# A change to a kernel

A Trainium2 kernel in raw Bass. Each change is traced through the code before it is run; then its result is given, and at the end why.

## The inputs

From the reference program:

~~~python
D_MODEL = 1024
BATCH = 1
SEQ = 512
DEPTH = 2
GRID_W = 64
CTX_LEN = 256
ATTN_HEADS = 4
ATTN_HEAD_DIM = 64
ATTN_V_DIM = 2 * ATTN_HEAD_DIM
ATTN_WIDTH = ATTN_HEADS * ATTN_V_DIM
QK_WIDTH = ATTN_HEADS * 2 * ATTN_HEAD_DIM
POOL_WINDOWS = (2, 4, 8, 16)
POOL_WIDTH = D_MODEL // 4
POOL_GROUP = POOL_WIDTH // len(POOL_WINDOWS)
CONV_WIDTH = D_MODEL // 4
CONV_KERNEL = 31
CONV_PAD = CONV_KERNEL // 2
MIX_WIDTH = ATTN_WIDTH + POOL_WIDTH + CONV_WIDTH
IN_WIDTH = 2 * QK_WIDTH + ATTN_WIDTH + POOL_WIDTH + 2 * CONV_WIDTH
SPLITS = (QK_WIDTH, 2 * QK_WIDTH, 2 * QK_WIDTH + ATTN_WIDTH,
          2 * QK_WIDTH + ATTN_WIDTH + POOL_WIDTH,
          2 * QK_WIDTH + ATTN_WIDTH + POOL_WIDTH + CONV_WIDTH)
FFN_HIDDEN = ((8 * D_MODEL + 3 * 256 - 1) // (3 * 256)) * 256
ROPE_THETA = 10000.0
EPS = 1e-6
BLOCK_Q = 128
DEPTH_2 = 1
V_HEAD_DIM = 128
QK_NOPE_DIM = 128
QK_ROPE_DIM = 64
Q_LORA_RANK = 256
KV_LORA_RANK = 256
MLA_HEADS = D_MODEL // (2 * V_HEAD_DIM)
def setup_inputs(seed=0):
    out = dict(first_inputs(seed))
    for name, value in second_inputs(seed + 1).items():
        if name != "x":
            out[name + "_2"] = value
    return out
def setup_inputs(seed=0):
    import zlib
    import numpy as np
    out = dict(_drawn_inputs(seed))
    spreads = {}
    factors = {'b_mod': 3.061,
     'norm1_g': 8.0,
     'q_norm_g': 8.0,
     'k_norm_g': 8.0,
     'lambda_q1': 6.71,
     'lambda_k1': 8.0,
     'lambda_q2': 27.064,
     'lambda_k2': 2.846,
     'subln_g': 46.277,
     'pool_scale': 8.0,
     'conv_dw_b': 64.0,
     'conv_ln_g': 64.0,
     'conv_ln_b': 64.0,
     'norm2_g': 6.446,
     'ctx_2': 6.376,
     'c_ctx_2': 2.701,
     'b_mod_2': 2.929,
     'g_norm_mix_2': 4.187,
     'g_norm_ffn_2': 16.298,
     'g_q_norm_2': 24.841,
     'w_uq_2': 3.503,
     'g_kv_norm_2': 24.499,
     'lb_fwd_2': 8.0,
     'lb_bwd_2': 8.0,
     'g_hgrn_norm_2': 44.445}
    for name, (base, spread) in spreads.items():
        noise = np.random.default_rng([zlib.crc32(name.encode()), seed]).standard_normal(out[name].shape)
        drawn = base * np.exp(spread * noise) if base else spread * noise
        out[name] = __import__('jax').numpy.asarray(drawn.astype(out[name].dtype))
    for name, factor in factors.items():
        out[name] = (out[name] * factor).astype(out[name].dtype)
    return out
~~~

## The kernel

This version passes the check below. Parts that the changes do not touch are left out, as marked.

~~~python
import math
from contextlib import ExitStack
import numpy as np
import concourse.bass as bass
from concourse import mybir
F32 = mybir.dt.float32
F32R = mybir.dt.float32r
I32 = mybir.dt.int32
ALU = mybir.AluOpType
ACT = mybir.ActivationFunctionType
AXX = mybir.AxisListType.X
P = 128
# ... lines 13 to 42 left out
def constants():
    c = np.zeros((P, C_N), np.float32)
    i = np.arange(P)
    c[:, C_ID:C_ID + P] = np.eye(P)
    c[:, C_ONE:C_ONE + P] = 1.0
    c[:, C_BLK:C_BLK + P] = i[:, None] // DH == i[None] // DH
    c[:, C_SWA:C_SWA + P] = i[:, None] == (i[None] ^ 1)
    c[:, C_SWB:C_SWB + P] = i[:, None] == (i[None] ^ 16)
    same = i[:, None] // CHUNK == i[None] // CHUNK
    c[:, C_MF:C_MF + P] = same & (i[:, None] <= i[None])
    c[:, C_MB:C_MB + P] = same & (i[:, None] >= i[None])
    for t in range(2):
        for half in range(2):
            w = WINDOWS[2 * t + half]
            rows = slice(64 * half, 64 * half + 64)
            c[rows, C_INVI + t] = np.float32(1.0 / w)
            left = [min(w, j + w - w // 2) for j in range(WPAD)]
            right = [min(w, WPAD - j + w // 2) for j in range(WPAD)]
            c[rows, C_INVE + 16 * t:C_INVE + 16 * t + 16] = (w / np.array(left + right)).astype(np.float32)
    c[:, C_EPS] = EPS
    c[:, C_EPS + 1] = 64 * EPS
    tok = np.arange(LAT)
    row, col = (tok // GRID_W).astype(np.float32), (tok % GRID_W).astype(np.float32)
    freq = (THETA ** (-np.arange(0, 32, 2, dtype=np.float32) / 32)).astype(np.float32)
    ang = np.concatenate([row[:, None] * freq, col[:, None] * freq], 1).astype(np.float32).T
    cos, sin = np.cos(ang), np.sin(ang)
    rot_a = np.zeros((P, 2, TOK), np.float32)
    rot_b = np.zeros((P, 2, TOK), np.float32)
    rot_a[:, 0, LAT:] = 1.0
    rot_b[:, 0, LAT:] = 1.0
    rot_a[:, 0, :LAT] = cos[i % 64 // 2]
    rot_a[:, 1, :LAT] = sin[i % 64 // 2] * np.where(i % 2 == 0, -1, 1)[:, None]
    j = i % 64
    rot_b[:, 0, :LAT] = cos[16 * (j // 32) + j % 16]
    rot_b[:, 1, :LAT] = sin[16 * (j // 32) + j % 16] * np.where(j % 32 < 16, -1, 1)[:, None]
    return c, rot_a, rot_b
EARLY = 7 * 256
PIECE = 512
AT_CQ, AT_CKV, AT_KPE, AT_HQ, AT_HI, AT_HG, AT_FF, AT_FB = 0, 256, 512, 576, 1088, 1600, 2112, 2624
LAST_IN = []
for half in (0, 256):
    LAST_IN += [[(at + half, 256)] for at in (AT_FF, AT_FB, AT_HQ, AT_HI)]
LAST_IN += [[(AT_CQ, 256)], [(AT_CKV, 256)], [(AT_KPE, 64), (AT_KPE, 64)], [(AT_HG, 128)], [(AT_HG + 128, 128)], [(AT_HG + 256, 256)]]
B_CQ, B_CKV, B_KPE, B_HG = 8, 9, 10, 11
LAST_PIECES = [3, 3, 2, 3, 3, 3, 2, 3, 2, 3, 2, 1, 1, 2]
def program(nc, a, out, layers=3):
    n_in = (10, 10, 14)
    base_in, base_out, base_ffn = [], [], []
    n = 0
    for l in range(3):
        base_in.append(n)
        base_out.append(n + n_in[l])
        base_ffn.append(n + n_in[l] + 4)
        n += n_in[l] + 4 + HID // P + 4 * len(GROUPS)
    blocks_used = n if layers == 3 else base_in[layers]
    tok_all = (TOK, LAT, LAT)
    parts = [[(0, LAT), (LAT, CTX)] if t == TOK else [(0, LAT)] for t in tok_all]
    units = []
    for l in range(3):
        us = []
        for h in range(HEADS):
            if l == 2:
                us += [dict(h=h, q=q * P, i=q, last=q == 3, k0=0, nk=TOK, g0=0, gw=LAT) for q in range(4)]
                continue
            us += [dict(h=h, q=q * P, i=q % 2, last=q % 2 == 1, k0=0, nk=TOK, g0=q // 2 * 2 * P, gw=2 * P)
                   for q in range(4)]
            if l == 0:
                us += [dict(h=h, q=LAT + q * P, i=q, last=q == 1, k0=LAT, nk=CTX, g0=LAT, gw=CTX) for q in range(2)]
        units.append(us)
    unit_base = [0, len(units[0]), len(units[0]) + len(units[1])]
    comps = (2, 2, 1)
    comp_base = [0, 2 * unit_base[1], 2 * unit_base[2]]
    pv_base = [0, 12, 20]
    mods_first = [(0, j) for j in range(8)]
    blocks_of_ffn = sum(GROUPS) + 4 * len(GROUPS)
    pair_in_block, pair_order = {}, []
    def place(pairs, blocks):
        for m, n in zip(pairs, blocks):
            pair_in_block[n] = m
            pair_order.append(m)
# ... lines 123 to 132 stand in the diff
    LO_AFTER_TAP = {(0, 9): 3, (0, 18): 4, (0, 30): 5, (1, 8): 7}
    def pair_both(m):
        return m[0] == 0 or m[1] < 4
    pair_ops = [0]
    for m in pair_order:
        pair_ops.append(pair_ops[-1] + (2 * KD if pair_both(m) else KD))
    def pairs_saved(m):
        return len(mods_first) + 2 * (pair_at[m] + 1)
    w_mod = [a["w_mod"][0], a["w_mod"][1], a["w_mod_2"][0]]
    b_mod = [a["b_mod"][0], a["b_mod"][1], a["b_mod_2"][0]]
    w_in = [a["w_in"][0], a["w_in"][1], a["w_in_2"][0]]
    w_out = [a["w_out"][0], a["w_out"][1], a["w_out_2"][0]]
    w_gate = [a["w_ffn_in"][0][:, 0:HID], a["w_ffn_in"][1][:, 0:HID], a["w_gate_2"][0]]
    w_up = [a["w_ffn_in"][0][:, HID:2 * HID], a["w_ffn_in"][1][:, HID:2 * HID], a["w_up_2"][0]]
    w_down = [a["w_ffn_out"][0], a["w_ffn_out"][1], a["w_down_2"][0]]
    def in_pieces(l, b):
        if l < 2:
            if b < 2:
                return [(1792 + 128 * b, 128), (2048 + 128 * b, 128)]
            if b < 4:
                return [(1536 + 128 * (b - 2), 128)]
            return [(256 * (b - 4), 256)]
        return LAST_IN[b]
    def in_width(l, b):
        return sum(w for _, w in in_pieces(l, b))
    ctx = ExitStack()
    with ctx:
        def sb(name, shape, dt=F32, scope=ctx):
            return scope.enter_context(nc.sbuf_tensor(name, shape, dt))
        def sem(name):
            return ctx.enter_context(nc.semaphore(name))
        const = sb("const", [P, C_N])
        rot = sb("rot", [P, 2, TOK])
        col_a = sb("col_a", [P, A_ROWS])
        col_b = sb("col_b", [P, P])
        col_c = sb("col_c", [64, 8])
        cond = sb("cond", [P, 2, KD, 2])
        lam = sb("lam", [P, 2])
        lam_exp = sb("lam_exp", [P, 4])
        lam_prod = sb("lam_prod", [64, 4])
        gsub = sb("gsub", [P, 2])
        modc = sb("modc", [P, 2, 48, 2])
        gscale = sb("gscale", [P, KD, 2])
        mod_bias = sb("mod_bias", [P, 2, 256])
        mod_ctx = sb("mod_ctx", [P, 2, 256])
        mod_row = mod_ctx[0:2, :, :]
        n_root = sb("n_root", [P, 6 * TOK // P])
        small = sb("small", [P, 2, 8])
        sums = sb("sums", [P, HEADS * TOK // P])
        sums_eps = sb("sums_eps", [P, HEADS * TOK // P])
        x = sb("x", [P, KD, TOK])
        raw = sb("raw", [P, 2, 2048])
        w_hi = sb("w_hi", [P, 2, 2048], F32R)
        w_lo = sb("w_lo", [P, 2, 2048], F32R)
        pool_wt = sb("pool_wt", [P, 2, P])
        mod_w = sb("mod_w", [P, 2, 2048])
        with ExitStack() as s:
            early_hi = sb("early_hi", [P, EARLY], F32R, s)
            early_lo = sb("early_lo", [P, EARLY], F32R, s)
        with ExitStack() as s:
            g_high = sb("g_high", [P, 3584], F32, s)
        with ExitStack() as s:
            qk_sq = sb("qk_sq", [P, 2, TOK], F32, s)
            qk_swap = sb("qk_swap", [P, 2, 2, LAT], F32, s)
        sq_hi = sb("sq_hi", [P, 2, TOK], F32R)
        swap_hi = sb("swap_hi", [P, 4 * LAT], F32R)
        qk_root = sb("qk_root", [P, 2 * HEADS, TOK // P, 2])
        lb = sb("lb", [P, 2, 2, HEADS])
        with ExitStack() as s:
            k_nope = sb("k_nope", [P, HEADS, TOK], F32, s)
            q_nope = sb("q_nope", [P, HEADS, LAT], F32, s)
            q_rope = sb("q_rope", [P, 2, LAT], F32, s)
        with ExitStack() as s:
            win_s = sb("win_s", [P, 2, POOL_W], F32, s)
            win_t = sb("win_t", [P, 2, POOL_W], F32, s)
            far_hi = sb("far_hi", [P, 3 * TOK + CTX], F32R, s)
        h_hi = sb("h_hi", [P, KD, TOK], F32R)
        with ExitStack() as s:
            probs = sb("probs", [P, 2, 2, TOK], F32, s)
            probs_t = sb("probs_t", [P, TOK // P, LAT], F32, s)
# ... lines 213 to 288 left out
        ps = ctx.enter_context(nc.psum_tensor("ps", [P, 4096], F32))
# ... lines 290 to 300 left out
        mod_saved, mod_mul, bias_clear, att_pair = sem("mod_saved"), sem("mod_mul"), sem("bias_clear"), sem("att_pair")
# ... lines 302 to 341 left out
        def ffn_blocks(l):
            b, g0 = base_ffn[l], 0
# ... lines 344 to 350 left out
            return mod_w[:, ring, 0:256]
        IN_MOD_AT, ATT_MOD_AT, MOD_AT = 3840, 0, 1792
        def pair_columns(n):
            return IN_MOD_AT if n in in_blocks else 2048 * (n % 2) + MOD_AT
        def CTX2_AT(n, half):
            return 2048 * (n % 2) + 1024 * half + 512
        in_blocks = {base_in[l] + b for l in range(2) for b in range(10)}
        def pair_out(copy, m, at):
            l, p = m
            if pair_both(m):
                ins = copy(modc[:, l % 2, 4 * p:4 * p + 4, :], ps[:, at:at + 8].rearrange("p (e c) -> p e c", c=2))
            else:
                ins = copy(modc[:, l % 2, 4 * p:4 * p + 4, 0:1], ps[:, at:at + 4].unsqueeze(2))
            ins.then_inc(mod_saved, 2)
        def turned_pair(n):
            m = pair_in_block.get(n)
            return m is not None and (base_ffn[0] <= n < base_in[1] and not pair_both(m) or base_ffn[1] <= n)
        def turn_columns(n, ring, i):
            return 2048 * (n % 2) + 1024 * ring + (768 if n < base_in[1] else 512) + P * i
        def pair_save(copy, n):
            if turned_pair(n):
                (l, p), first = pair_in_block[n], turn_columns(n, 0, 0) % 1024
                chains = 2 if pair_both((l, p)) else 1
                to = modc[:, l % 2, 4 * p:4 * p + 4, 0:chains].rearrange("p (r e) c -> p r e c", r=2)
                frm = ps[:, 2048 * (n % 2):2048 * (n % 2) + 2048].rearrange("p (r x) -> p r x", r=2)
                frm = frm[:, :, first:first + 2 * chains * P].rearrange("p r (e c q) -> p r e c q", e=2, c=chains)
                for ring in range(2):
                    ins = nc.vector.tensor_reduce(to[:, ring, :, :], frm[:, ring, :, :, :], AXX, ALU.add)
                ins.then_inc(mod_saved, 2)
            elif n in pair_in_block:
                pair_out(copy, pair_in_block[n], pair_columns(n))
        def in_at(s, t, t0):
            return 1536 * s + (1024 + 256 * t if t0 else 512 * t)
        qk_ring = [qk_sq[:, :, :]] * 3 + [v_nat[:, 0:3, :].rearrange("p a b -> p (a b)").rearrange("p (s t) -> p s t", t=TOK)]
        early_blocks = [n for l in range(3) for n in ([base_in[l] + 1] if l else []) + [base_ffn[l] + 1]]
        NORM_ADDED = 5
        def freed(n):
            return n // 2 - (n_in[2] // 2 if n >= base_out[2] else 0)
        def early_floats(n):
            return min(EARLY, block_floats(n))
        def early_number(n):
            return sum(block_floats(m) > EARLY for m in early_blocks if m <= n)
        def f_base(l, g0):
            return l * (HID // P) + g0
        ED = 2 * HEADS
        vec_dmas = 14 + 3 + 2 + 1 + 4 + 4
        XT_STEPS = 12
        q_scale = 1.0 / math.sqrt(192)
        @block.sync
        def _(sp):
            sp.dma_start(const[:, :], a["const"]).then_inc(const_in, 16)
            sp.dma_start(x_in[:, 0:4, :], a["x"][0].rearrange("(t p) d -> p t d", p=P)).then_inc(x_in_done, 16)
            sp.dma_start(x_in[:, 4:6, :], a["ctx"][0].rearrange("(t p) d -> p t d", p=P)).then_inc(x_in_done, 16)
            def load_first_mod(i):
                if i >= 4:
                    sp.wait_ge(mod_sum, i - 3)
                sp.dma_start(first_w[i % 4].rearrange("p (k n) -> p k n", n=256),
                             w_mod[0][:, 256 * i:256 * i + 256].rearrange("(k p) n -> p k n", p=P)
                             ).then_inc(first_landed[i % 4], 16)
            def load_pair(m):
                l, p = m
                i = pair_at[m]
                if i == 0:
                    sp.wait_ge(mod_sum, len(mods_first))
                else:
                    sp.wait_ge(mod_saved, pairs_saved(pair_order[i - 1]))
                for ring in range(2):
                    cols = slice(512 * p + 256 * ring, 512 * p + 256 * ring + 256)
                    sp.dma_start(mod_w[:, ring, :].rearrange("p (k n) -> p k n", n=256),
                                 w_mod[l][:, cols].rearrange("(k p) n -> p k n", p=P)).then_inc(mod_landed, 16)
                cols = slice(512 * p, 512 * p + 512)
                sp.dma_start(mod_bias[0:1, :, :], b_mod[l][cols].rearrange("(o s n) -> o s n", o=1, s=2)
                             ).then_inc(mod_landed, 16)
            load_after = {}
            for q, m in zip(pair_order[:-1], pair_order[1:]):
                blocks = [n for n, pair in pair_in_block.items() if pair == q]
                if blocks:
                    load_after.setdefault(blocks[0] + 3, []).append(m)
            load_after.setdefault(base_in[0] + 3, []).append(pair_order[0])
            load_after[base_in[0] + 7] = load_after.pop(base_in[0] + 8)
# ... lines 431 to 439 stand in the diff
                    load_pair(m)
            def load_swap(l, j):
                n = base_in[l] + 4 + j
                sp.wait_ge(psum_free[n % 2], n // 2 + 1)
                if l or j >= 2:
                    sp.wait_ge(p_rot, 4 * l + j - 1 if j >= 2 else 4 * l)
                for odd in range(2):
                    sp.dma_start(qk_swap[odd:P:2, j % 2, :, :], qk[1 - odd:P:2, 2 * j:2 * j + 2, 0:LAT]
                                 ).then_inc(p_swap[j % 2], 16)
            def load_in(l, b):
                n = base_in[l] + b
                s = n % 2
                if n >= 2:
                    sp.wait_ge(lo_ready, n - 1)
                w = in_width(l, b)
                to = raw[:, s, 0:KD * w].rearrange("p (k n) -> p k n", n=w)
                pieces = in_pieces(l, b)
                at = 0
                for first, width in pieces:
                    src = w_in[l][:, first:first + width].rearrange("(k p) n -> p k n", p=P)
                    if len(pieces) == 2:
                        sp.dma_start(to[:, :, at:at + width], src).then_inc(w_landed[s], 16)
                    else:
                        sp.dma_start(to[:, 0:4, :], src[:, 0:4, :]).then_inc(w_landed[s], 16)
                        sp.dma_start(to[:, 4:8, :], src[:, 4:8, :]).then_inc(w_landed[s], 16)
                    at += width
            def load_cols(n, s, weights, cols, k):
                sp.wait_ge(lo_ready, n - 1)
                to = raw[:, s, 0:k * 256].rearrange("p (k n) -> p k n", n=256)
                src = weights[:, cols].rearrange("(k p) n -> p k n", p=P)
                sp.dma_start(to[:, 0:k // 2, :], src[:, 0:k // 2, :]).then_inc(w_landed[s], 16)
                sp.dma_start(to[:, k // 2:k, :], src[:, k // 2:k, :]).then_inc(w_landed[s], 16)
            sp.wait_ge(vec_in, 16 * vec_dmas)
            sp.dma_start(mod_bias0[0:1, :], b_mod[0][0:2048].rearrange("(o n) -> o n", o=1)).then_inc(first_bias, 16)
            for i in range(4):
                load_first_mod(i)
            for b in range(2):
                load_in(0, b)
            for i in range(4, len(mods_first)):
                load_first_mod(i)
            sp.wait_ge(bias_clear, 1)
            sp.dma_start(rot[:, :, :], a["rot_a"]).then_inc(rot_in, 16)
            for l in range(layers):
                for b in range(n_in[l]):
                    if l > 0 or b >= 2:
                        load_in(l, b)
                        load_pairs_after(base_in[l] + b)
                    if l == 2 and b == B_HG + 2:
                        sp.wait_ge(g_b, ED)
                        sp.wait_ge(g_turned, ED - 1)
                        sp.dma_start(rot[:, :, :], a["rot_b"]).then_inc(rot_in, 16)
                    if l == 2 and b == B_HG:
                        sp.wait_ge(g_b, ED)
                        sp.wait_ge(l_ss, 1)
                        for k in range(2):
                            src = a["w_uq_2"][0][k * P:(k + 1) * P, :].rearrange("p (h n) -> p h n", h=HEADS)
                            sp.dma_start(w_uq[:, k, 0:512].rearrange("p (h n) -> p h n", h=HEADS), src[:, :, 0:P]).then_inc(uq_in, 16)
                            sp.dma_start(w_uq[:, k, 512:768].rearrange("p (h n) -> p h n", h=HEADS), src[:, :, P:192]
                                         ).then_inc(uq_in, 16)
                            sp.dma_start(w_ukv[:, k, :], a["w_ukv_2"][0][k * P:(k + 1) * P, :]).then_inc(uq_in, 16)
                    if l < 2 and b >= 7:
                        load_swap(l, b - 7)
                for b in range(4):
                    load_cols(base_out[l] + b, b % 2, w_out[l], slice(256 * b, 256 * b + 256), KD)
                    load_pairs_after(base_out[l] + b) if b < 3 else None
                    if l < 2 and b == 0:
                        load_swap(l, 3)
                        if l == 0:
                            sp.wait_ge(pad_ready, 1)
                        else:
                            sp.wait_ge(pw_ps, 2 * l)
                        for g in range(4):
                            half = 64 * (g % 2)
                            sp.dma_start(pool_wt[half:half + 64, g // 2, half:half + 64], a["pool_w"][l][g]).then_inc(pw_in, 16)
                    if l == 1 and layers == 3 and b == 1:
                        sp.wait_ge(gemm_done, base_in[1] + 10)
                        sp.dma_start(ctx2_in, a["ctx_2"][0].rearrange("(t p) d -> p t d", p=P)).then_inc(ctx2_landed, 16)
                if l == 1 and layers == 3:
                    sp.wait_ge(gemm_done, base_out[1] + 2)
                load_pairs_after(base_out[l] + 3)
# ... lines 520 to 716 left out
        def double_pe(pe, l, values, before_last):
# ... lines 718 to 768 left out
            def first_score():
                pe.wait_ge(psum_free[0], base_out[l] // 2)
# ... lines 771 to 773 left out
            def rest():
                pe.wait_ge(psum_free[1], base_out[l] // 2)
# ... lines 776 to 883 left out
        def block_floats(n):
            for l in range(3):
                if n < base_out[l]:
                    return KD * in_width(l, n - base_in[l])
                if n < base_ffn[l]:
# ... lines 889 to 903 left out
        def state_at(c):
            place = {8: 0, 9: 0, 10: 1, 11: 1, 0: 2, 1: 2, 2: 3, 3: 3}
            if c in place:
                return 1536 + 512 * (c % 2) + P * place[c]
# ... lines 908 to 913 left out
        def last_layer_pe(pe, products, block_ready, views):
# ... lines 915 to 956 left out
            def keys(e):
# ... lines 958 to 969 left out
                early, late = (0, mid) if d == 0 else (mid, 0)
                for c in range(NCH_LAT):
                    row, at = CHUNK * (c % 2), A_AT + CHUNK * (c // 2)
                    for q0, k0, kw in ((late, 0, CHUNK), (early, early, mid)):
# ... lines 974 to 1019 left out
            for b in range(4, 10):
# ... lines 1021 to 1023 left out
                elif LAST_PIECES[b] == 3:
# ... lines 1025 to 1061 left out
            for h in range(HEADS):
                if h < 2:
                    pe.wait_ge(l_turned, h + 1)
                elif h == 2:
# ... lines 1066 to 1093 left out
        def last_layer_act(act, next_hi, split_hi):
            act.wait_ge(lb_diff, 1)
            act.activation(lb[:, :, 0, :], lb[:, :, 1, :], ACT.Sigmoid).then_inc(lb_ready, 1)
            def evacuate(b, i):
# ... lines 1098 to 1111 left out
                elif b in (2, 6):
                    ins = act.activation(hq[:, h + i, :], frm, ACT.Copy)
                elif b in (3, 7):
                    ins = act.activation(v_h[:, 2 * i:2 * i + 2, 128 * h:128 * h + 256], two, ACT.Copy)
                elif b == B_CQ:
                    act.activation(l_square[0][:, i, :], frm, ACT.Square).then_inc(l_sq, 1)
                    ins = act.activation(cq[:, i, :], frm, ACT.Copy, scale=col_a[:, A_GQ + i:A_GQ + i + 1])
                elif b == B_CKV:
# ... lines 1120 to 1127 left out
                elif b == B_KPE:
# ... lines 1129 to 1346 left out
        def _(pool):
# ... lines 1348 to 1380 left out
            for l in range(layers):
# ... lines 1382 to 1416 left out
                else:
                    pool.wait_ge(lo_ready, base_out[0])
                for b in range(2):
                    split_lo(base_out[l] + b, b, KD * 256)
                if l < 2:
                    pool.wait_ge(gemm_done, base_out[l])
# ... lines 1423 to 1447 left out
                for b in range(2, 4):
                    split_lo(base_out[l] + b, b % 2, KD * 256)
# ... lines 1450 to 1455 left out
        def _(act):
# ... lines 1457 to 1538 left out
            for l in range(layers):
# ... lines 1540 to 1549 left out
                else:
# ... lines 1551 to 1599 left out
                    for b in range(10):
# ... lines 1601 to 1607 left out
                        pair_save(lambda to, frm: act.activation(to, frm, ACT.Copy), n)
# ... lines 1609 to 1616 left out
                        elif b < 4:
# ... lines 1618 to 1621 left out
                        elif b < 8:
# ... lines 1623 to 1625 left out
                            elif l:
# ... lines 1627 to 1685 left out
                last_blocks(2 * l + 1, base_out[l])
# ... lines 1687 to 1708 left out
        def _(dve):
# ... lines 1710 to 1774 left out
            def pair_steps(m, lo, hi):
# ... lines 1776 to 1779 left out
                for step in range(lo, hi):
# ... lines 1781 to 1786 left out
                    elif step:
# ... lines 1788 to 1790 left out
            def pair_all(m):
                pair_steps(m, 0, 2 * KD if pair_both(m) else KD)
            def pair_halves(n):
                if n in pair_in_block:
                    m = pair_in_block[n]
                    pair_steps(m, KD if pair_both(m) else KD // 2, 2 * KD if pair_both(m) else KD)
                if n + 1 in pair_in_block:
                    m = pair_in_block[n + 1]
# ... lines 1799 to 1841 left out
            for l in range(layers):
# ... lines 1843 to 1898 left out
                            y = conv_acc[:, t, t0 + (PAD if t0 else 0):t0 + (PAD if t0 else 0) + tw]
                            ins = dve.scalar_tensor_tensor(y, ps[:, CONV_AT + t0:CONV_AT + t0 + tw], -1.0 / 256, y,
                                                           ALU.mult, ALU.add)
                        ins.then_inc(c_yc, 1)
                    if l == 0:
                        pair_steps((0, 6), KD, 2 * KD)
                        own_lo(8)
                        inverse(1)
                        rotate(1)
                        own_lo(9)
                    for j in range(2, 4):
                        inverse(j)
                        rotate(j)
                        if j == 2:
                            c_root = n_root[:, HEADS * T // P:(HEADS + 1) * T // P]
                            dve.wait_ge(c_std, l + 1)
                            dve.reciprocal(c_root, c_root).then_inc(c_inv, 1)
                            if l == 0:
                                pair_steps(PAIR_ATT, 0, KD)
                    dve.wait_ge(c_turned, l + 1)
                    for t in range(2):
                        for t0, tw in parts[l]:
                            y = conv_acc[:, t, t0 + (PAD if t0 else 0):t0 + (PAD if t0 else 0) + tw]
                            ins = dve.tensor_tensor(y, y, ps[:, CONV_AT + t0:CONV_AT + t0 + tw], ALU.mult)
                        ins.then_inc(c_yn, 1)
                    if l == 0:
                        pair_steps(PAIR_ATT, KD, 2 * KD)
                    finish_k(4)
                    split_heads_lo(dve, l, 0)
                    finish_k(5)
                    def background(u):
                        if u in (0, 2, 4):
                            split_heads_lo(dve, l, 1 + u // 2)
                    double_dve(dve, l, link, background, finish_k)
                    tiles = T // P
                    def head_args(first, end, number, at):
                        dve.wait_ge(m_ss, 2 * l + number)
                        cols = slice(tiles * first, tiles * end)
                        dve.tensor_tensor(n_root[:, cols], sums_eps[:, cols], ps[:, at:at + tiles * (end - first)], ALU.add
                                          ).then_inc(m_arg, 1)
                    def head_inverse(first, end, number):
                        dve.wait_ge(m_std, 2 * l + number)
                        root = n_root[:, tiles * first:tiles * end]
                        dve.reciprocal(root, root).then_inc(m_inv, 1)
                    head_args(0, HEADS - 1, 1, 0)
                    dve.wait_ge(at_t, turn_number(l, len(units[l]) - 1))
                    for t in range(2):
                        dve.wait_ge(m_hi, 8 * l + 1 + t)
                        for t0, tw in parts[l]:
                            at = t0 + (PAD if t0 else 0)
                            ins = dve.tensor_tensor(h_lo[:, MIX_AT[6 + t], t0:t0 + tw], conv_acc[:, t, at:at + tw],
                                                    h_hi[:, MIX_AT[6 + t], t0:t0 + tw].bitcast(F32), ALU.subtract)
                        ins.then_inc(m_lo, 1)
                    head_inverse(0, HEADS - 1, 1)
                    dve.wait_ge(at_t, turn_number(l, len(units[l])))
                    for t in range(2):
                        dve.wait_ge(m_hi, 8 * l + 3 + t)
                        for t0, tw in parts[l]:
                            at = pool_at(t, t0)
                            ins = dve.scalar_tensor_tensor(h_lo[:, MIX_AT[4 + t], t0:t0 + tw], ps[:, at:at + tw],
                                                           col_a[:, A_PS + 2 * l + t:A_PS + 2 * l + t + 1],
                                                           h_hi[:, MIX_AT[4 + t], t0:t0 + tw].bitcast(F32),
                                                           ALU.mult, ALU.subtract)
                        ins.then_inc(m_lo, 1)
                    head_args(HEADS - 1, HEADS, 2, SUM_LAST)
                    head_inverse(HEADS - 1, HEADS, 2)
                    def head_low(h):
                        dve.wait_ge(m_hi, 8 * l + 5 + h)
                        dve.tensor_tensor(h_lo[:, MIX_AT[h], 0:T], mix_f[:, h % 2, 0:T], h_hi[:, MIX_AT[h], 0:T].bitcast(F32),
                                          ALU.subtract).then_inc(m_lo, 1)
                    for h in range(HEADS):
                        dve.wait_ge(m_turned, 4 * l + h + 1)
                        if h >= 2:
                            dve.wait_ge(m_lo, 8 * l + 4 + h - 1)
                        at = 2048 + 1024 * (h % 2)
                        dve.scalar_tensor_tensor(mix_f[:, h % 2, 0:T], qk[:, h, 0:T], gsub[:, l:l + 1], ps[:, at:at + T],
                                                 ALU.mult, ALU.mult).then_inc(m_o, 1)
                        if h:
                            head_low(h - 1)
                    head_low(HEADS - 1)
# ... lines 1979 to 1986 stand in the diff
                    pair_save(dve.tensor_copy, n)
                    if l == 1 and layers == 3 and b < 2:
                        for half in range(2):
                            dve.tensor_copy(x[:, 4 * half:4 * half + 4, LAT + b * P:LAT + (b + 1) * P],
                                            ps[:, CTX2_AT(n, half):CTX2_AT(n, half) + 512].rearrange("p (k t) -> p k t", t=P))
                    if b == 0:
                        dve.wait_ge(mod_saved, pairs_saved((l, 5)))
                    add_to_x(n, b, l, 16, parts[l], 2 * l + 1)
                    if b < 2:
                        add_block(2 * l + 1, b)
                norm(2 * l + 1, (A_N2, A_N2 + 8, A_GF)[l], pairs_saved((l, 9)))
                for b_up, b_down, g0, g in ffn_blocks(l):
                    for i in range(g):
                        n = b_up + i
                        s, f = n % 2, f_base(l, g0) + i
                        pair_halves(n)
                        dve.wait_ge(f_silu, f + 1)
                        pair_save(dve.tensor_copy, n)
                        dve.tensor_tensor(ffn_h[:, s, 0:T], ffn_sg[:, s, 0:T], ps[:, 2048 * s + 1024:2048 * s + 1024 + T],
                                          ALU.mult).then_inc(psum_free[s], 1)
                        dve.wait_ge(f_hi, f + 1)
                        dve.tensor_tensor(hid_lo[:, i, 0:T], ffn_h[:, s, 0:T], hid_hi[:, i, 0:T].bitcast(F32), ALU.subtract
                                          ).then_inc(f_lo, 1)
                    for b in range(4):
                        n = b_down + b
                        pair_halves(n)
                        ends = g0 + g == HID // P
                        if not ends or b < 3:
                            dve.wait_ge(gemm_done, n + 1)
                        pair_save(dve.tensor_copy, n)
                        if g0 == 0 and b == 0:
                            dve.wait_ge(mod_saved, pairs_saved((l, 11)))
                        add_to_x(n, b, l, 40, parts[l], 2 * l + 2 if ends else None)
                        if g0 + g == HID // P and b < 2:
                            add_block(2 * l + 2, b)
            if layers == 3:
                norm(6, A_GFIN, 0)
        @block.tensor
        def _(pe):
            def first_mods():
                pe.wait_ge(first_bias, 16)
                for i in range(len(mods_first) + 1):
                    if i < len(mods_first):
                        at = FIRST_AT[i % 3]
                        pe.wait_ge(first_landed[i % 4], 16 * (i // 4 + 1))
                        if i >= 3:
                            pe.wait_ge(mod_saved, i - 2)
                        for k in range(KD):
                            pe.matmul(ps[0:2, at:at + 256], cond[:, 0, k, :], first_w[i % 4][:, 256 * k:256 * k + 256],
                                      start=(k == 0), stop=False)
                        pe.matmul(ps[0:2, at:at + 256], ones[0:1, 0:2], mod_bias0[0:1, 256 * i:256 * i + 256],
                                  start=False, stop=True).then_inc(mod_sum, 1)
                    if i:
                        at = FIRST_AT[(i - 1) % 3] + 256
                        pe.wait_ge(mod_copied, i)
                        for e in range(2):
                            ins = pe.matmul(ps[:, at + 2 * e:at + 2 * e + 2], mod_row[:, (i - 1) % 2, P * e:P * e + P],
                                            ident[0:2, 0:2], start=True, stop=True)
                        ins.then_inc(mod_cols, 1)
            def norm(ni, next_block):
                pe.wait_ge(psum_free[0], freed(next_block)) if next_block else None
                T = norm_tokens(ni)
                for i, (src, needed) in enumerate(((n_acc[:, :], None), (sq[:, 0, :], KD - 1), (sq[:, 1, :], KD))):
                    if needed:
                        pe.wait_ge(n_sq, KD * ni + needed)
                    else:
                        pe.wait_ge(n_added, NORM_ADDED * (ni + 1))
                    ins = token_columns(pe, 0, src, T // P, i == 0, i == 2)
                ins.then_inc(n_ss, 1)
                pe.wait_ge(psum_free[1], freed(next_block)) if next_block else None
                pe.wait_ge(n_spread, ni + 1)
                for j in range(T // P):
                    ins = pe.transpose(ps[:, RSTD_AT + P * j:RSTD_AT + P * j + P], n_wide[:, j, :], ident)
                ins.then_inc(n_turned, 1)
            def pair_sum(m, at):
                both = pair_both(m)
                pe.wait_ge(mod_mul, pair_ops[pair_at[m] + 1])
                for ring in range(2):
                    for e in range(2):
                        for part in range(2 if both else 1):
                            to = at + (4 * ring + 2 * e + part if both else 2 * ring + e)
                            ins = pe.matmul(ps[:, to:to + 1], mod_part(ring, part, both)[:, P * e:P * e + P], ones[:, 0:1],
                                            start=True, stop=True)
                return ins
            def pair_turn(n):
                m = pair_in_block[n]
                both = pair_both(m)
                pe.wait_ge(mod_mul, pair_ops[pair_at[m] + 1])
                for ring in range(2):
                    for e in range(2):
                        for part in range(2 if both else 1):
# ... lines 2078 to 2080 left out
            def block_pair(n):
                if n not in pair_in_block:
# ... lines 2083 to 2085 left out
                return lambda: pair_sum(pair_in_block[n], pair_columns(n))
# ... lines 2087 to 2167 left out
            for l in range(layers):
# ... lines 2169 to 2172 left out
                else:
# ... lines 2174 to 2269 left out
                    def second_root():
                        turn_root(5)
                        if l == 0:
                            pe.wait_ge(psum_free[0], base_out[0] // 2)
# ... lines 2274 to 2318 left out
                for b in range(4):
                    n = base_out[l] + b
# ... lines 2321 to 2326 left out
                norm(2 * l + 1, base_ffn[l])
# ... lines 2328 to 2373 left out
~~~

## The check

Each version is built for the chip and then run in the instruction-level simulator with its race detector on. The run must end, and the outputs must be finite and agree with the reference within bounds. A version can fail by a data race, a semaphore race, a deadlock, NaN or inf, wrong values, a read of memory that it has not written, or a refusal by the build. The simulator fills memory that was never written with NaN and refuses most reads of bytes that still belong to an earlier tile. The race detector takes semaphore waits and drains, with what follows from them, as order. Queue order serves between TensorE's matmuls and transposes, except in the row-tile case below; on another engine it does not order a compute instruction's write after an earlier compute instruction's read, whatever the distance. It also counts as data races, when nothing orders them, two engines on one PSUM bank and 32-partition quadrant, reads included; two matmuls from different row tiles of one tiling mode into one bank and quadrant; and two Pool instructions in which different Q7 cores both read or both write the same 16 partitions, the cores being counted from each operand's start partition. A wait on an engine's compute instruction covers its earlier compute instructions. Most reads of SBUF or PSUM bytes last written under another tensor's name are refused, padding included.

## Change 1, to the kernel above

~~~diff
--- before.py
+++ after.py
@@ -123,10 +123,10 @@
     place([(0, 4), (0, 5), (0, 6)], [base_in[0] + b for b in (1, 5, 7)])
     PAIR_ATT = (0, 7)
     pair_order.append(PAIR_ATT)
-    place([(0, 8), (0, 9)], [base_out[0] + b for b in (0, 2)])
-    place([(0, 10), (0, 11)], [base_ffn[0] + b for b in (1, 3)])
+    place([(0, 8), (0, 9)], [base_out[0] + b for b in (1, 3)])
+    place([(0, 10), (0, 11)], [base_ffn[0] + b for b in (3, 5)])
     if layers > 1:
-        place([(1, p) for p in range(12)], [base_ffn[0] + 6 + 5 * p // 2 for p in range(12)])
+        place([(1, p) for p in range(12)], [base_ffn[0] + 8 + 5 * p // 2 for p in range(12)])
     if layers > 2:
         place([(2, p) for p in range(12)], [base_ffn[1] + 1 + 3 * p for p in range(12)])
     pair_at = {m: i for i, m in enumerate(pair_order)}
@@ -431,9 +431,9 @@
             after = pair_order[pair_at[PAIR_ATT] + 1]
             load_after[base_out[0] + 3] = [after] + load_after.get(base_out[0] + 3, [])
             if layers > 2:
-                late = load_after[base_ffn[0] + 36]
+                late = load_after[base_ffn[0] + 38]
                 assert late == [(2, 0)]
-                del load_after[base_ffn[0] + 36]
+                del load_after[base_ffn[0] + 38]
                 load_after[base_out[1] + 3] = late
             def load_pairs_after(n):
                 for m in load_after.get(n, []):
@@ -1979,8 +1979,8 @@
                 for b in range(4):
                     n = base_out[l] + b
                     if l == 0 and b == 0:
-                        pair_all(pair_in_block[n])
-                    elif l == 0:
+                        pair_all((0, 8))
+                    elif l == 0 and b >= 2:
                         pair_halves(n)
                     if b < 3:
                         dve.wait_ge(gemm_done, n + 1)
~~~

### Trace

**Step 1. The hunks.**
- Hunk 1 moves (0,8),(0,9) from `base_out[0]` + 0, 2 to + 1, 3. It moves (0,10),(0,11) from `base_ffn[0]` + 1, 3 to + 3, 5, and all (1,p) two blocks later. It touches `pair_in_block`, `load_after`, the `ps` columns per parity, `mod_w`, `mod_bias`, `modc` and `mod_saved`.
- Hunk 2 changes the key of the late (2,0) load from + 36 to + 38.
- Hunk 3 changes the DVE work in the out blocks: `pair_all((0, 8))` in block 0, nothing in block 1, and `pair_halves(n)` from b = 2.

**Step 2. Numbers.** `n_in[0]` is 10, so `base_in[0]` = 0, `base_out[0]` = 10 and `base_ffn[0]` = 14. HID is 2816, which is 22 columns of 128. The new places are (0,8) at 11, (0,9) at 13, (0,10) at 17, (0,11) at 19, (1,0) at 22, (1,1) at 24, a middle one (1,6) at 14+8+15 = 37, and (1,11) at 14+8+27 = 49. The order in `pair_order` is unchanged, so `pair_at`, `pair_ops` and `pairs_saved` keep their values.

**Step 3. Does the assert on the late load hold?** The pair (1,11) sits at `base_ffn[0]` + 35, and its successor is registered at `blocks[0] + 3` = + 38. That entry is [(2,0)]. The pair (1,10) is at + 33, so it registers (1,11) at + 36, and no second pair reaches key 38. The assert holds, and the load moves to `base_out[1] + 3` as before.

**Step 4. Do the loads come in time?** The pair (0,6) at 7 puts (0,7) at key 10. The pair (0,7) has no block, so (0,8) comes from `load_after[base_out[0] + 3] = [after] + ...`, key 13. The pair (0,8) at 11 now puts (0,9) at key 14, where it stood at 13 before. Is that too late for block 13? The load of block 14 waits `lo_ready` ≥ 13, which means blocks 0 to 12 are split. Slot 0 of the split weights for block 12 should need only block 10 consumed, though the split's own waits are left out. `load_pair((0,9))` then waits `mod_saved` for (0,8), saved in block 11. Nothing in that chain needs block 13, so the printed lines show no cycle. For (0,10) the key is 16 and for (0,11) it is 20, with the same spacing relative to their predecessors.

**Step 5. DVE multiply steps in the out blocks.** At b = 0, `pair_all((0, 8))` runs all 16 steps. At b = 1 nothing runs; calling `pair_halves(11)` would have repeated part of (0,8), so the skip is consistent. At b = 2, n = 12 has no pair and n + 1 = 13 has (0,9), so the first half runs. At b = 3, `pair_halves(13)` runs steps 8 to 15 of (0,9), and block 14 has no pair. The counts on `mod_mul` come out right: each step is done once and in pair order.

**Step 6. Saving (0,8) at block 11.** The DVE executes `if b < 3: dve.wait_ge(gemm_done, n + 1)` with b = 1, so it waits for 12, then `pair_save(dve.tensor_copy, 11)`. The pair's sums belong to block 11 through `block_pair`, and the wait is on a PE completion. Matmuls complete in program order, and the increment is presumably on the block's end (the PE lines are left out). This is the form blocks 10 and 12 had.

**Step 7. Saving (0,9) at block 13. Which wait covers that read?** With b = 3 the condition `if b < 3` is false, so no `gemm_done` wait is issued. The next line is `pair_save(dve.tensor_copy, n)`. `turned_pair(13)` is false, because 13 < `base_ffn[0]`, so `pair_out` runs. `pair_columns(13)` is 2048 + 1792 = 3840, and `pair_both((0,9))` is true, so DVE copies `ps[:, 3840:3848]` to `modc[:, 0, 36:40, :]`. These columns lie in bank 7.

The writer is PE's `pair_sum`, which begins with `pe.wait_ge(mod_mul, pair_ops[pair_at[m] + 1])`. That value is reached only by the last step of (0,9), issued by DVE in `pair_halves(13)` immediately before the save. PE can therefore write these columns only after that step, and DVE has no later wait on PE before its copy. No left-out PE line can order the copy after the sums, since the wait for that would have to stand on DVE, and the DVE lines between are printed in full: `pair_halves`, the skipped wait, the save.

Could a wait hidden in `pair_steps` close it? Anything it waits on comes before its own last increment, and `pair_sum` starts after that increment. So no wait there can cover the sums.

**Step 8. What the unordered copy meets.** PE writes 3840 to 3847 while DVE reads them, with no order in either direction. The block's own matmuls also use bank 7 in all four quadrants: with T = 768 the second output half would reach columns 3584 to 3840. DVE would read that bank while PE writes it, and the PSUM page calls two engines on one bank and quadrant a collision. The stale values there are those of (0,8) from block 11, so the bytes are written and finite. They would be the wrong scale for `norm(1)`, whose wait `pairs_saved((0,9))` is met by the premature `mod_saved` increment.

**Step 9. Was b = 3 ever used with a pair before?** The old out places were b = 0 and 2. The FFN has the same exemption, `if not ends or b < 3`. With three groups the old (1,11) at + 33 would have been exactly that exempt last block, which suggests four groups; `GROUPS` is left out. With four, + 35 is b = 1 of the last group and has its wait.

**Step 10. (0,11) at `base_ffn[0]` + 5.** DVE waits `pairs_saved((l, 11))` at the first group's b = 0. If the first group had fewer than six up blocks, that wait would stand before the save and never end. `GROUPS` is not printed, so this stays open; it would come after block 13 in any case.

**Step 11. FFN columns.** The pairs (1,0) to (1,3) sit at + 8, 10, 13 and 15 and still use 1792 to 1799 of their half, beyond the 1024 + 768 of the up product. The turned ones use 768 to 1023. Neither overlaps.

**Step 12. Weighing.** The unguarded DVE read in block 13 is certain on every schedule, since PE's write is released by the instruction just ahead of the read. A possible hang in the first FFN group ranks below it and later. Wrong scales would be the consequence of the same missing wait. The forecast is a data race on PSUM columns 3840 to 3847.

Verdict before the run: it fails with a data race (chance of passing: 4 in 100).

### Result

The version failed with a data race.

~~~text
PsumBankConflict: PSUM bank conflict (core 0): DVE READ(ps) and the earlier PE WRITE(ps) both use PSUM bank 7, partitions 0-31, and nothing orders them: the earlier instruction is PE instruction #2062 and engine DVE is only synchronized with PE instructions through #2006.
Prior Instruction I-9219 :  PE Matmult out=[dt.float32@ps_set+3584:[[4096, 128], [1, 256]]] in=[dt.float32r@h_hi_set+1280:[[6144, 128], [1, 256]], dt.float32r@w_hi_set+3968:[[4096, 128], [1, 128]]] start_tensor_calc=False stop_tensor_calc=False tile_size=(128, 128) tile_position=(0, 0) 
Current Instruction I-4419 : DVE TensorCopy out=[dt.float32@modc_set+72:[[192, 128], [1, 8]]] in=[dt.float32@ps_set+3840:[[4096, 128], [1, 8]]]  update:S[mod_saved]+=2
~~~

## Trying a fix

Step 7 of the trace found this fault. `TensorCopy` I-4419 is its save of (0,9), reading `ps` from 3840; PE #2062 writes columns 3584 to 3839 of the same bank 7, while DVE is ordered only through #2006. For block 13, the copy needs `gemm_done` to reach 14. The FFN exemption is mended alike.

~~~diff
--- before.py
+++ after.py
@@ -1983,5 +1983,5 @@
                     elif l == 0 and b >= 2:
                         pair_halves(n)
-                    if b < 3:
+                    if b < 3 or n in pair_in_block:
                         dve.wait_ge(gemm_done, n + 1)
                     pair_save(dve.tensor_copy, n)
@@ -2012,5 +2012,5 @@
                         pair_halves(n)
                         ends = g0 + g == HID // P
-                        if not ends or b < 3:
+                        if not ends or b < 3 or n in pair_in_block:
                             dve.wait_ge(gemm_done, n + 1)
                         pair_save(dve.tensor_copy, n)
~~~

Block 13 now waits for 14 on `gemm_done` before `pair_save`, after the multiplies that PE needs, so no printed cycle arises. Likely the increment closes the whole block with the pair's sums, as in blocks 10 to 12. The left-out PE lines could treat b = 3 otherwise, and the first FFN group's size could still make the wait for (0,11) hang. Both seem less likely than a pass. The FFN edit adds no wait if there are four groups. Chance of passing: 73 in 100.

The patched version passed the check.

The patched version passed: the order that `gemm_done` gives at 14 covers PE's writes to the bank. It was not run on a chip. The patch cures the fault and keeps every moved placement. It gives up any overlap of block 13's matmuls with its `add_to_x`. That the increment closes the whole block was a guess at left-out PE lines. The FFN hunk was not tested alone, and adds no wait with four groups.

## Why change 1 failed

The deciding rule is in the check's text: two engines on one PSUM bank and quadrant need an order, reads included, even at disjoint columns. Before the change the out-block pairs stood at b = 0 and 2, where `if b < 3` held and the wait stood ahead of the save.

A chip would be harmed: by the Trainium skill's page "PSUM — Partial Sum Buffer" an overlapping access raises `PSUM_COLLISION` and readers mostly get wrong data.

The trace in hindsight. The forecast was right. Step 7 decided it by finding no PE wait between `pair_halves(13)` and the save, and step 8 named the meeting with the block's own matmuls that the message prints. Step 7 is false in "printed in full": the end of `pair_halves` and parts of `pair_steps` are left out, but the message shows that no wait there orders the copy after the block's matmuls. Step 11 is false in "The turned ones use 768 to 1023": `turn_columns` adds 1024 for ring 1, so 1792 to 2047 are used too; the up product at 1024 to 1791 still stays clear. Step 10 is also false in "fewer than six": in the down block b = 0, `pair_save` stands before the wait on `pairs_saved((l, 11))`, so with five up blocks (0,11) at + 5 would still be saved in time, and fewer than five would be needed for the hang. Step 8 is one column too far in "3584 to 3840": the product ends at 3839. Steps 4, 6, 9 and 10 leaned on left-out lines or a guess. The patched version keeps these placements and passed, which settles the load cycle doubted in step 4 and the hang doubted in step 10. The stale scales of step 8 were not run.

To carry over. When work is moved to another trip of a loop, evaluate every guarded wait ahead of it for that trip; a PSUM read needs an order, before or after, against every access of another engine to its bank and quadrant, including those to other columns.
